# A change to a kernel

A Trainium2 kernel in raw Bass. Each change is traced through the code before it is run; then its result is given, and at the end why.

## The inputs

From the reference program:

~~~python
D_MODEL = 1024
BATCH = 1
SEQ = 2048
DEPTH = 1
DEC_BATCH = 8
DEC_SEQ = 8
PAST_LEN = 4096
PAGE_SIZE = 128
HEAD_DIM = 64
N_GROUPS = 3
WINDOWS = (128, 512, 2048)
DILATIONS = (1, 4, 16)
N_BACK = 128
HEADS_PER_GROUP = D_MODEL // 128
A_HEADS = N_GROUPS * HEADS_PER_GROUP
A_QKV = A_HEADS * HEAD_DIM
A_OUT = HEADS_PER_GROUP * HEAD_DIM
ATTN_BLOCK = 128
ATTN_SCALE = HEAD_DIM ** -0.5
B_HEADS = D_MODEL // 256
B_F_HEAD = 128
B_I_HEAD = D_MODEL // (2 * B_HEADS)
B_F = B_HEADS * B_F_HEAD
B_I = B_HEADS * B_I_HEAD
B_OUT = B_I
CHUNK = 64
IN_COLS = 3 * A_QKV + A_OUT + 2 * B_F + B_I + B_OUT + 2 * D_MODEL
EPS = 1e-6
kernel_name = 'hybrid_dilated_attn_hgrn2_decode_step'
_drawn_inputs = setup_inputs
def setup_inputs(seed: int = 0) -> dict:
    key = jax.random.key(seed)
    ks = jax.random.split(key, 20)
    def nrm(k, shape, s):
        return jax.random.normal(k, shape, jnp.float32) * s
    kv_shape = lambda g: (DEPTH, DEC_BATCH, min(WINDOWS[g], PAST_LEN), 2, HEADS_PER_GROUP, HEAD_DIM)
    return {
        'x_prompt': nrm(ks[0], (BATCH, SEQ, D_MODEL), 1.0),
        'x_sample': nrm(ks[1], (DEC_BATCH, DEC_SEQ, D_MODEL), 1.0),
        'cache_kv_g0': nrm(ks[2], kv_shape(0), 1.0),
        'cache_kv_g1': nrm(ks[3], kv_shape(1), 1.0),
        'cache_kv_g2': nrm(ks[4], kv_shape(2), 1.0),
        'state_hgrn': nrm(ks[5], (DEPTH, DEC_BATCH, B_HEADS, B_F_HEAD, B_I_HEAD), 0.3),
        'c_prompt': nrm(ks[6], (BATCH, D_MODEL), 1.0),
        'c_sample': nrm(ks[7], (DEC_BATCH, D_MODEL), 1.0),
        'norm_gain': 1.0 + nrm(ks[8], (DEPTH, D_MODEL), 0.1),
        'w_ada': nrm(ks[9], (DEPTH, D_MODEL, 3 * D_MODEL), 0.5 * D_MODEL ** -0.5),
        'b_ada': nrm(ks[10], (DEPTH, 3 * D_MODEL), 0.01),
        'w_in': nrm(ks[11], (DEPTH, D_MODEL, IN_COLS), D_MODEL ** -0.5),
        'q_norm_gain': 1.0 + nrm(ks[12], (DEPTH, HEAD_DIM), 0.1),
        'k_norm_gain': 1.0 + nrm(ks[13], (DEPTH, HEAD_DIM), 0.1),
        'hgrn_lb_logits': nrm(ks[14], (DEPTH + 1, B_F), 0.5),
        'hgrn_out_norm_gain': 1.0 + nrm(ks[15], (DEPTH, B_I_HEAD), 0.1),
        'w_branch_a': nrm(ks[16], (DEPTH, A_OUT, D_MODEL), A_OUT ** -0.5),
        'w_branch_b': nrm(ks[17], (DEPTH, B_OUT, D_MODEL), B_OUT ** -0.5),
        'w_out': nrm(ks[18], (DEPTH, D_MODEL, D_MODEL), D_MODEL ** -0.5),
    }
def setup_inputs(seed=0):
    import zlib
    import numpy as np
    out = dict(_drawn_inputs(seed))
    spreads = {}
    factors = {'cache_kv_g0': 8.0,
     'cache_kv_g1': 4.667,
     'cache_kv_g2': 25.456,
     'q_norm_gain': 8.0,
     'hgrn_out_norm_gain': 5.418}
    for name, (base, spread) in spreads.items():
        noise = np.random.default_rng([zlib.crc32(name.encode()), seed]).standard_normal(out[name].shape)
        drawn = base * np.exp(spread * noise) if base else spread * noise
        out[name] = __import__('jax').numpy.asarray(drawn.astype(out[name].dtype))
    for name, factor in factors.items():
        out[name] = (out[name] * factor).astype(out[name].dtype)
    return out
~~~

## The kernel

This version passes the check below. Parts that the changes do not touch are left out, as marked.

~~~python
from contextlib import ExitStack
import concourse.bass as bass
from concourse import mybir
ALU = mybir.AluOpType
ACT = mybir.ActivationFunctionType
F32 = mybir.dt.float32
F32R = mybir.dt.float32r
U32 = mybir.dt.uint32
AX = mybir.AxisListType
P = 128
D = 1024
KD = D // P
SEQ = 2048
SB, ST = 8, 8
NS = SB * ST
NT = SEQ + NS
G = 3
DIL = (1, 4, 16)
PAIRS = 4
HD = 64
BLK = SEQ // P
# ... lines 22 to 24 left out
CH = 512
NCH = SEQ // CH
ORow = 132
# ... lines 28 to 32 left out
        return r + 4 * P * b, 4, b > 0
    return i, 16, False
def first_signals(pool, sems):
    for sem in sems:
        pool.sem_inc(sem, 1)
def phase_input(nc, t, dr):
    DVE_KD = 5
    with ExitStack() as ctx:
        sb = lambda name, *a: ctx.enter_context(nc.sbuf_tensor("input_" + name, *a))
# ... lines 42 to 48 stand in the diff
        c_rec = sb("c_rec", [P, KD, 9], F32)
        c_act = sb("c_act", [P, KD, 9], F32)
        b_sb = sb("b_sb", [P, 24], F32)
        gain_sb = sb("gain_sb", [P, KD], F32)
        ones_d = sb("ones_d", [P, P], F32)
        w_ada = [sb(f"w_ada{i}", [P, KD, CH], F32) for i in range(2)]
        x_sb = [sb(f"x_sb{i}", [P, KD, CH], F32) for i in range(2)]
        x_sq = sb("x_sq", [P, KD, CH], F32)
        log_ms = sb("log_ms", [P, CH], F32)
        rstd = sb("rstd", [P, CH], F32)
        ada_ps, gate_ps = ps("ada_ps", [P, 56, 9], F32), ps("gate_ps", [P, 56, 9], F32)
        ss_ps = ps("ss_ps", [P, CH], F32)
        small = sem("small_loaded")
        w_in = [sem(f"w_ada_loaded{i}") for i in range(2)]
# ... lines 63 to 67 left out
        hT, mod, gate = t["hT"], t["mod"], t["gate"]
        xs = dr["xT"]
        with nc.Block() as block:
            @block.gpsimd
            def _(pool):
                first_signals(pool, sems)
            @block.sync
            def _(sp):
# ... lines 76 to 84 left out
                def load_w(c):
                    if c >= 2:
                        sp.wait_ge(ada_done, 1 + c - 1)
                    sp.dma_start(w_ada[c % 2][:, :, :], dr["w_ada"][c]).then_inc(w_in[c % 2], 16)
# ... lines 89 to 93 left out
            def _(pe):
                def sums(c):
# ... lines 96 to 101 left out
                def vectors(c):
                    pe.wait_ge(w_in[c % 2], 1 + 16 * (c // 2 + 1))
# ... lines 104 to 114 left out
            def _(act):
                act.preload_act_table_set("natural_log_exp_and_others")
                act.wait_ge(small, 1 + 64)
                act.activation(c_exp[:, :, :], c_sb[:, :, :], ACT.Exp, scale=-1.0).then_inc(c_done, 1)
# ... lines 119 to 122 left out
                def leave(nth, xn, n):
                    act.wait_ge(ss_done, 1 + nth)
                    act.wait_ge(xn_done, 1 + xn)
                    act.activation(log_ms[:, 0:n], ss_ps[:, 0:n], ACT.Ln, bias=t["eps"][:, 0:1]).then_inc(ms_done, 1)
                    act.wait_ge(ms_done, 1 + nth)
                    act.activation(rstd[:, 0:n], log_ms[:, 0:n], ACT.Exp, scale=-0.5).then_inc(r_done, 1)
# ... lines 129 to 138 left out
            def _(dve):
                dve.wait_ge(c_done, 1 + 1)
                dve.tensor_scalar(c_rec[:, :, :], c_exp[:, :, :], 1.0, None, ALU.add).then_inc(steps, 1)
                dve.wait_ge(steps, 1 + 1)
                dve.reciprocal(c_exp[:, :, :], c_rec[:, :, :]).then_inc(steps, 1)
                dve.wait_ge(steps, 1 + 2)
                dve.tensor_tensor(c_act[:, :, :], c_exp[:, :, :], c_sb[:, :, :], ALU.mult).then_inc(silu_done, 1)
                def normed(c):
                    n = CH if c < NCH else NS
                    dve.wait_ge(r_done, 1 + c + 1)
                    dve.tensor_tensor(hT[:, :, c * CH:c * CH + n], x_sb[c % 2][:, :, 0:n],
                                      rstd[:, 0:n].unsqueeze(1).broadcast_to([P, KD, n]), ALU.mult).then_inc(xn_done, 1)
# ... lines 151 to 153 left out
                dve.tensor_tensor(mod[:, :, :], ada_ps[:, 0:16, :], b_sb[:, 0:16].unsqueeze(2).broadcast_to([P, 16, 9]),
                                  ALU.add).then_inc(steps, 1)
                dve.wait_ge(steps, 1 + 3)
                dve.tensor_scalar(mod[:, 8:16, :], mod[:, 8:16, :], 1.0, None, ALU.add).then_inc(steps, 1)
                dve.wait_ge(steps, 1 + 4)
                dve.tensor_tensor(mod[:, 8:16, :], mod[:, 8:16, :], gain_sb[:, :].unsqueeze(2).broadcast_to([P, 8, 9]),
                                  ALU.mult).then_inc(mod_done, 1)
# ... lines 161 to 163 left out
                for k in range(DVE_KD):
                    dve.tensor_scalar(hT[:, k, 0:SEQ], hT[:, k, 0:SEQ], mod[:, 8 + k, 0:1], mod[:, k, 0:1],
                                      ALU.mult, ALU.add).then_inc(h_done, 1)
                per_token = lambda a: a.unsqueeze(3).broadcast_to([P, KD, SB, ST])
                split = lambda a: a.rearrange("p k (b t) -> p k b t", t=ST)
                dve.tensor_tensor(split(x_sb[0][:, :, 0:NS]), split(hT[:, :, SEQ:NT]), per_token(mod[:, 8:16, 1:9]),
                                  ALU.mult).then_inc(steps, 1)
                dve.wait_ge(steps, 1 + 5)
                dve.tensor_tensor(split(hT[:, :, SEQ:NT]), split(x_sb[0][:, :, 0:NS]), per_token(mod[:, 0:8, 1:9]),
                                  ALU.add).then_inc(h_done, 1)
# ... lines 174 to 179 stand in the diff
        sb = lambda name, *a: ctx.enter_context(nc.sbuf_tensor("attention_" + name, *a))
        ps = lambda name, *a: ctx.enter_context(nc.psum_tensor("attention_" + name, *a))
        sems = []
        def sem(name):
            sems.append(ctx.enter_context(nc.semaphore("attention_" + name)))
            return sems[-1]
        hT = t["hT"]
        w_sb = [sb(f"w_{x}", [P, KD, P], F32) for x in "qkv"]
        qk = [[sb(f"{x}T{g}", [P, NT], F32) for g in range(G)] for x in "qk"]
        v_sb = [sb(f"v{g}", [P, BLK + 1, 2, HD + 1], F32) for g in range(G)]
        dist = [sb(f"dist{g}", [P, 2, 2 * P], F32) for g in range(G)]
# ... lines 191 to 196 left out
        o_out = sb("o_out", [P, BLK, ORow], F32)
        gains = sb("gains", [P, 2], F32)
        ident, ones_h = t["ident"], sb("ones_h", [P, P], F32)
        u_ps = [ps(f"u_ps{i}", [P, CH], F32) for i in range(3)]
        ss_ps = ps("ss_ps", [P, CH], F32)
        s_ps = [ps(f"s_ps{h}", [P, 2 * P], F32) for h in range(2)]
        t_ps = ps("t_ps", [P, 4, P], F32)
        o_ps = ps("o_ps", [P, 2, HD + 1], F32)
        const_in = sem("const_loaded")
        w_in = [sem(f"w_{x}_loaded") for x in "qkv"]
        dist_in = sem("dist_loaded")
        ones_set, gain_set = sem("ones_set"), sem("gain_set")
        unit_done, sq_done, ss_done, ms_done, r_done, evac_done = (sem(n) for n in
            ("unit_done", "sq_done", "ss_done", "ms_done", "r_done", "evac_done"))
# ... lines 211 to 213 left out
        half_out = [sem(f"o_half{i}_stored") for i in range(2)]
        kv_out = sem("kv_stored")
        KV = 16 * 5
        def project_unit(pe, g, n, i):
# ... lines 218 to 222 left out
            if j == 0:
                pe.wait_ge(w_in[kind], 1 + n * 16 + 16)
# ... lines 225 to 229 left out
            elif j < NCH:
                for b in range(4):
                    lo, step, _ = block_tokens(g, 4 * j + b)
# ... lines 233 to 238 left out
            mm.then_inc(unit_done, 1)
# ... lines 240 to 246 left out
        def square_unit(act, n, i):
# ... lines 248 to 250 left out
            act.wait_ge(unit_done, 1 + n * UNITS + (i + 1))
            act.wait_ge(ss_done, 1 + n * 10 + i)
            act.activation(sq[:, 0:w], u_ps[i % 3][:, 0:w], ACT.Square).then_inc(sq_done, 1)
        def root(act, n, i):
# ... lines 255 to 261 left out
            act.activation(rstd[:, 0:w], log_ms[:, 0:w], ACT.Exp, scale=-0.5).then_inc(r_done, 1)
        def leave_unit(dve, g, n, i):
            kind, j = divmod(i, 5)
            u = u_ps[i % 3]
            if i == 0:
                dve.wait_ge(kv_out, 1 + (n - 1) * KV if not isinstance(n, int) or n > 1 else 0)
# ... lines 268 to 280 left out
        def key_range(g, i):
            lo, step, before = block_tokens(g, i)
            first = 0 if before else 1
            return lo - (0 if first else P * step), step, first
        def score(pe, g, a, i):
# ... lines 286 to 288 left out
            lo, step, _ = block_tokens(g, i)
            klo, _, first = key_range(g, i)
# ... lines 291 to 295 left out
        def turn(pe, g, a, i):
            pe.wait_ge(exp_done, 1 + a * 32 + (2 * i + 2))
            pe.wait_ge(copy_done, 1 + a * 16 + i)
            first = key_range(g, i)[2]
# ... lines 300 to 303 left out
        def weigh(pe, g, a, i):
            pe.wait_ge(copy_done, 1 + a * 16 + (i + 1))
            pe.wait_ge(o_done, 1 + a * 16 + i)
            first = key_range(g, i)[2]
# ... lines 308 to 312 left out
        def largest(dve, g, a, i):
# ... lines 314 to 318 left out
            first = key_range(g, i)[2]
# ... lines 320 to 325 left out
        def weights(act, g, a, i):
            act.wait_ge(t_done, 1 + a * 16 + i)
            first = key_range(g, i)[2]
# ... lines 329 to 332 left out
        def copy_turned(act, g, a, i):
            act.wait_ge(t_done, 1 + a * 16 + (i + 1))
            act.wait_ge(pv_done, 1 + a * 16 + i)
            first = key_range(g, i)[2]
# ... lines 337 to 400 left out
        def sp_stage(sp, g, jp, a, ng, njp, n, last):
            mg, mjp = ((ng + 1), njp) if n is not None and ng < 2 else (0, jp if n is None else njp + 1)
            load = n is not None and not last
# ... lines 404 to 420 left out
        def stages(eng, stage):
            stage(eng, None, None, None, 0, 0, 0, False)
            def pair(jp, last):
                for g in range(G):
                    ng, njp = ((g + 1), jp) if g < 2 else (0, jp + 1)
                    n = jp * 3 + (g + 1)
                    if last and g == 2:
                        ng = njp = n = None
                    stage(eng, g, jp, jp * 3 + g, ng, njp, n, last and g == 1)
# ... lines 430 to 432 left out
        with nc.Block() as block:
            @block.sync
            def _(sp):
                sp.wait_ge(ones_set, 1 + G)
                sp.dma_start(gains[:, :], dr["qk_gain"]).then_inc(const_in, 16)
                sp.dma_start(ones_h[:, :], dr["ones_h"]).then_inc(const_in, 16)
                load_distances(sp, 0, 0)
                for kind in range(3):
                    load_weights(sp, 0, 0, kind)
                stages(sp, sp_stage)
                sp.wait_ge(kv_out, 1 + 12 * KV)
                sp.wait_ge(half_out[0], 1 + 12 * 32)
                sp.wait_ge(half_out[1], 1 + 12 * 32)
            @block.gpsimd
            def _(pool):
                first_signals(pool, sems)
                for g in range(G):
                    pool.memset(v_sb[g][:, :, :, HD:HD + 1], 1.0).then_inc(ones_set, 1)
            @block.tensor
            def _(pe):
                pe.wait_ge(const_in, 1 + 32)
                pe.wait_ge(ones_set, 1 + G)
                stages(pe, lambda e, g, jp, a, ng, njp, n, last: pe_stage(e, g, a, ng, n))
            @block.scalar
            def _(act):
                act.preload_act_table_set("natural_log_exp_and_others")
                stages(act, lambda e, g, jp, a, ng, njp, n, last: act_stage(e, g, a, ng, n))
            @block.vector
            def _(dve):
                dve.wait_ge(const_in, 1 + 32)
                dve.tensor_scalar(gains[:, 0:1], gains[:, 0:1], -(HD ** -0.5), None, ALU.mult).then_inc(gain_set, 1)
                dve.wait_ge(gain_set, 1 + 1)
                stages(dve, lambda e, g, jp, a, ng, njp, n, last: dve_stage(e, g, a, ng, n))
def phase_sample(nc, t, dr):
    COLS = 3 * CH + P + 3 * ST
    GROUP_OF_BANK = (1, 2, 2, 0)
    QJ = G * HD + 2 * ST
    with ExitStack() as ctx:
        sb = lambda name, *a: ctx.enter_context(nc.sbuf_tensor("sample_" + name, *a))
        ps = lambda name, *a: ctx.enter_context(nc.psum_tensor("sample_" + name, *a))
        sems = []
        def sem(name):
            sems.append(ctx.enter_context(nc.semaphore("sample_" + name)))
            return sems[-1]
# ... lines 477 to 506 left out
        bank = lambda c: slice(c * CH, min((c + 1) * CH, COLS))
        with nc.Block() as block:
            @block.gpsimd
            def _(pool):
                first_signals(pool, sems)
            @block.sync
            def _(sp):
# ... lines 514 to 533 left out
            def _(pe):
# ... lines 535 to 577 left out
            def _(act):
                act.preload_act_table_set("natural_log_exp_and_others")
                with act.Fori(0, SB // 2) as i:
                    act.wait_ge(least_done, 1 + i + 1)
                    act.wait_ge(inv_done, 1 + i)
                    act.activation(probs[:, :], probs[:, :], ACT.Exp, scale=-1.0, bias=least[:, 0:1],
                                   accum_out=total[:, 0:1]).then_inc(exp_done, 1)
                    for r in range(4):
                        act.wait_ge(t_done, 1 + i * 4 + (r + 1))
                        act.wait_ge(pv_done, 1 + i)
                        n = 4 if r < 3 else 1
                        act.copy(probsT[:, 4 * r:4 * r + n, :], t_ps[r % 2][:, 0:n, :]).then_inc(copy_done, 1) if r < 3 else \
                            act.copy(probsT[:, 12:13, :], t_ps[1][:, 0:1, :])
                    act.copy(probsT[0:G * ST, KEYS, :], t_ps[1][0:G * ST, 1, :]).then_inc(copy_done, 1)
            @block.vector
            def _(dve):
# ... lines 594 to 624 left out
def phase_hgrn(nc, t, dr):
    with ExitStack() as ctx:
        sb = lambda name, *a: ctx.enter_context(nc.sbuf_tensor("hgrn_" + name, *a))
        ps = lambda name, *a: ctx.enter_context(nc.psum_tensor("hgrn_" + name, *a))
        sems = []
        def sem(name):
            sems.append(ctx.enter_context(nc.semaphore("hgrn_" + name)))
            return sems[-1]
        hT = t["hT"]
# ... lines 634 to 662 left out
        w_in = [sem(f"w{k}_loaded") for k in range(3)]
# ... lines 664 to 670 left out
        width = lambda j: CH if j < 4 else NS
        cols = lambda j: slice(j * CH, j * CH + width(j))
# ... lines 673 to 972 left out
        def new_states(dve, h):
# ... lines 974 to 979 left out
            for b in range(2):
                part = s_new[:, 4 * b:4 * b + 4, :]
                last = dve.tensor_tensor(part, part, l_ps[b][:, :, :], ALU.subtract)
# ... lines 983 to 1010 left out
        with nc.Block() as block:
            @block.gpsimd
            def _(pool):
                first_signals(pool, sems)
                heads(pool, pool_step)
            @block.sync
            def _(sp):
                for dst, src in ((level[:, :, :], "level"), (seq[:, :], "seq_s"), (ones_i[:, :], "ones_i"),
                                 (o_gain[:, :], "o_gain"), (lb2[:, :, :], "lb")):
                    sp.dma_start(dst, dr[src]).then_inc(const_in, 16)
                for kind in range(3):
                    sp.dma_start(w_sb[kind][:, :, :], dr["w_b"][0, kind]).then_inc(w_in[kind], 16)
                heads(sp, sp_step)
                sp.wait_ge(state_out, 1 + 16 * BH)
                sp.wait_ge(s_new_out, 1 + 16 * BH)
            @block.tensor
            def _(pe):
                pe.wait_ge(const_in, 1 + 80)
                heads(pe, pe_step)
            @block.scalar
            def _(act):
                act.preload_act_table_set("natural_log_exp_and_others")
                act.wait_ge(s["lb_steps"], 1 + 2)
                act.activation(lb_e[:, :, :], lb2[:, :, :], ACT.Exp).then_inc(s["lb_steps"], 1)
                heads(act, act_step)
            @block.vector
            def _(dve):
# ... lines 1038 to 1055 left out
def phase_join(nc, t, dr):
    UNITS = 10
    UNITS_OF_STEP = ((0,), (1,), (2,), (3, 4), (5,), (6,), (7,), (8, 9))
    SMALL, STEPS = 7, 5
    with ExitStack() as ctx:
        sb = lambda name, *a: ctx.enter_context(nc.sbuf_tensor("join_" + name, *a))
        ps = lambda name, *a: ctx.enter_context(nc.psum_tensor("join_" + name, *a))
        sems = []
        def sem(name):
            sems.append(ctx.enter_context(nc.semaphore("join_" + name)))
            return sems[-1]
        hT, oT_a, oT_b = t["hT"], t["oT_a"], t["oT_b"]
# ... lines 1068 to 1078 left out
        w_in = [sem(f"w{i}_loaded") for i in range(2)]
        diff_done, e_done, small, sums, t_done, copy_done, s_copied = (sem(n) for n in
            ("diff_done", "e_done", "small", "sums", "t_done", "copy_done", "s_copied"))
        z_done, clamp_done, eu_done, log_done, max_done, sig_done, silu_done, x_done = (sem(n) for n in
            ("z_done", "clamp_done", "eu_done", "log_done", "max_done", "sig_done", "silu_done", "x_done"))
        def cols(u):
            c = u % 5
            return slice(c * CH, c * CH + (CH if c < NCH else NS))
        def width(u):
            return CH if u % 5 < NCH else NS
# ... lines 1089 to 1096 left out
        def clamp_z(dve, n0, i, u):
            nth = i * UNITS + (n0 + u)
# ... lines 1099 to 1102 left out
        def log_z(act, n0, i, u):
            nth = i * UNITS + (n0 + u + 1)
# ... lines 1105 to 1109 left out
        def larger_z(dve, n0, i, u):
            nth = i * UNITS + (n0 + u + 1)
# ... lines 1112 to 1115 left out
        def sigmoid_z(act, n0, i, u):
            nth = i * UNITS + (n0 + u + 1)
# ... lines 1118 to 1120 left out
        def silu_z(dve, n0, i, u):
            nth = i * UNITS + (n0 + u + 1)
# ... lines 1123 to 1169 left out
        with nc.Block() as block:
            @block.gpsimd
            def _(pool):
                first_signals(pool, sems)
                with pool.Fori(0, 2) as i:
                    for u in range(UNITS):
                        apply_z(pool, 0, i, u, oT_b)
                pool.wait_ge(copy_done, 1 + BLK)
                pool.wait_ge(s_copied, 1 + 1)
                with pool.Fori(0, 2) as i:
                    for u in range(UNITS):
                        apply_z(pool, 2 * UNITS, i, u, oT_a)
            @block.sync
            def _(sp):
                w_of = lambda n: dr["w_b"][n, 3] if n < BH else dr["w_za"][n - BH]
                src = dr["sums"].rearrange("g j (b p) c -> b p (g j) c", p=P)
                sp.dma_start(w_z[0][:, :, :], w_of(0)).then_inc(w_in[0], 16)
                sp.dma_start(w_z[1][:, :, :], w_of(1)).then_inc(w_in[1], 16)
                for b in range(BLK):
                    if b >= 2:
                        sp.wait_ge(sums, 1 + STEPS * (b - 1))
                    sp.dma_start(rows[b % 2][:, :, :].rearrange("p (a h) c -> p a (h c)", h=2), src[b]).then_inc(rows_in[b % 2], 16)
                    if b in (5, 9):
                        n = b // 4 + 1
                        sp.wait_ge(z_done, 1 + 5 * (n - 1))
                        sp.dma_start(w_z[n % 2][:, :, :], w_of(n)).then_inc(w_in[n % 2], 16)
                for n in range(4, 8):
                    sp.wait_ge(z_done, 1 + 5 * (n - 1))
                    sp.dma_start(w_z[n % 2][:, :, :], w_of(n)).then_inc(w_in[n % 2], 16)
            @block.tensor
            def _(pe):
                with pe.Fori(0, 2) as i:
                    for j in range(8):
                        for u in UNITS_OF_STEP[j]:
                            project_z(pe, 0, i, u, 16)
                        if j:
                            turn(pe, i, j - 1)
                    turn(pe, i, 7)
                with pe.Fori(0, 2) as i:
                    for u in range(UNITS):
                        project_z(pe, 2 * UNITS, i, u, 48)
            @block.scalar
            def _(act):
                act.preload_act_table_set("natural_log_exp_and_others")
                with act.Fori(0, 2) as i:
                    for j in range(8):
                        act.wait_ge(diff_done, 1 + i * 8 + (j + 1))
                        act.activation(wgt[:, :], wgt[:, :], ACT.Exp).then_inc(e_done, 1)
# ... lines 1218 to 1229 left out
            def _(dve):
                dve.tensor_copy(oT_a[:, :, SEQ:NT], t["oT_s"][:, :, :]).then_inc(s_copied, 1)
                with dve.Fori(0, 2) as i:
# ... lines 1233 to 1243 left out
                with dve.Fori(0, 2) as i:
# ... lines 1245 to 1248 left out
                        larger_z(dve, 2 * UNITS, i, u)
                    silu_z(dve, 2 * UNITS, i, UNITS - 1)
def phase_merge(nc, t, dr):
    UNITS = 10
    with ExitStack() as ctx:
        sb = lambda name, *a: ctx.enter_context(nc.sbuf_tensor("merge_" + name, *a))
        ps = lambda name, *a: ctx.enter_context(nc.psum_tensor("merge_" + name, *a))
        sems = []
# ... lines 1257 to 1277 stand in the diff
            def _(pool):
                first_signals(pool, sems)
            @block.sync
            def _(sp):
                load(sp, 0, 0)
                load(sp, 1, 1)
                def iteration(i, last):
                    for u in range(UNITS):
                        sp.wait_ge(m_done, 1 + i * UNITS + (u + 1))
                        sp.dma_start(dr["merged"][i * 2 + u // 5, :, cols(u)], out[u % 2][:, 0:width(u)]) \
                          .then_inc(stored[u % 2], 16)
                        if u % 5 == 4 and not last:
                            load(sp, i * 2 + (u // 5 + 2), u // 5)
                with sp.Fori(0, 3) as i:
                    iteration(i, False)
                iteration(3, True)
                for b in range(2):
                    sp.wait_ge(stored[b], 1 + 4 * 5 * 16)
            @block.tensor
# ... lines 1297 to 1337 stand in the diff
def phase_output(nc, t, dr):
    HALF = KD // 2
    with ExitStack() as ctx:
        sb = lambda name, *a: ctx.enter_context(nc.sbuf_tensor("output_" + name, *a))
        ps = lambda name, *a: ctx.enter_context(nc.psum_tensor("output_" + name, *a))
        sems = []
        def sem(name):
            sems.append(ctx.enter_context(nc.semaphore("output_" + name)))
            return sems[-1]
        gate = t["gate"]
        m_raw = [sb(f"m_raw{i}", [P, HALF, CH], F32) for i in range(2)]
        m_high, m_low = sb("m_high", [P, KD, NT], F32R), sb("m_low", [P, KD, NT], F32R)
        w_raw = [sb(f"w_raw{i}", [P, KD, P], F32) for i in range(2)]
        w_high = [sb(f"w_high{i}", [P, KD, P], F32R) for i in range(2)]
        w_low = [sb(f"w_low{i}", [P, KD, P], F32R) for i in range(2)]
        y_sb = [sb(f"y{i}", [P, NT], F32) for i in range(2)]
        gated = sb("gated", [P, NS], F32)
        gate_c = sb("gate_c", [P, 9], F32)
        banks = [ps(f"bank{i}", [P, CH], F32) for i in range(5)]
        m_in = [sem(f"m{i}_loaded") for i in range(2)]
        w_in = [sem(f"w{i}_loaded") for i in range(2)]
        x_in = [sem(f"x{i}_loaded") for i in range(2)]
        stored = [sem(f"y{i}_stored") for i in range(2)]
        m_high_done, m_low_done, w_high_done, w_low_done = (sem(n) for n in
            ("m_high_done", "m_low_done", "w_high_done", "w_low_done"))
        mm_done, y_done, gc_done, g_done = sem("mm_done"), sem("y_done"), sem("gc_done"), sem("g_done")
        width = lambda u: CH if u < NCH else NS
        cols = lambda u: slice(u * CH, u * CH + width(u))
        def tiles(eng, tile):
            tile(eng, 0, 0, 0, True, False)
# ... lines 1368 to 1373 left out
        def merged_high(act, u):
            for b, nth, k, c, n in halves_of(u):
                act.wait_ge(m_in[b], 1 + 16 * (nth + 1))
                act.copy(m_high[:, k, c], m_raw[b][:, :, 0:n]).then_inc(m_high_done, 1)
        def merged_low(dve, u):
            for b, nth, k, c, n in halves_of(u):
                dve.wait_ge(m_high_done, 1 + 2 * nth + (b + 1))
                dve.tensor_tensor(m_low[:, k, c], m_raw[b][:, :, 0:n], m_high[:, k, c], ALU.subtract) \
                   .then_inc(m_low_done, 1)
        def weights_high(act, m, b, nth):
            act.wait_ge(w_in[b], 1 + nth * 16 + 16)
            if not isinstance(m, int) or m >= 2:
                act.wait_ge(mm_done, 1 + m * 5 - 5)
            act.copy(w_high[b][:, :, :], w_raw[b][:, :, :]).then_inc(w_high_done, 1)
        def weights_low(dve, m, b):
            dve.wait_ge(w_high_done, 1 + m + 1)
            dve.tensor_tensor(w_low[b][:, :, :], w_raw[b][:, :, :], w_high[b][:, :, :], ALU.subtract) \
               .then_inc(w_low_done, 1)
        def pe_tile(pe, m, b, nth, first, last):
            pe.wait_ge(w_low_done, 1 + m + 1)
            for u in range(5):
                bank = banks[u][:, 0:width(u)]
                if not first:
                    pe.wait_ge(y_done, 1 + m * 5 + (u - 4))
                if first:
                    pe.wait_ge(m_low_done, 1 + 2 * (u + 1))
                for k in range(KD):
                    high, low = m_high[:, k, cols(u)], m_low[:, k, cols(u)]
                    pe.matmul(bank, w_high[b][:, k, :], high, start=(k == 0), stop=False)
                    pe.matmul(bank, w_high[b][:, k, :], low, start=False, stop=False)
                    mm = pe.matmul(bank, w_low[b][:, k, :], high, start=False, stop=(k == KD - 1))
                mm.then_inc(mm_done, 1)
        def act_tile(act, m, b, nth, first, last):
            if first:
                weights_high(act, 0, 0, 0)
                for u in range(5):
                    merged_high(act, u)
                weights_high(act, 1, 1, 0)
            elif not last:
                weights_high(act, m + 1, 1 - b, nth if b == 0 else nth + 1)
            act.wait_ge(y_done, 1 + m * 5 + 5)
            act.dma_start(dr["yT"][m], y_sb[b][:, :]).then_inc(stored[b], 16)
        def dve_tile(dve, m, b, nth, first, last):
# ... lines 1417 to 1419 left out
            dve.wait_ge(x_in[b], 1 + nth * 16 + 16)
            dve.wait_ge(g_done, 1 + m)
            dve.tensor_copy(gate_c[:, :], gate[:, bass.ds(m, 1), :].rearrange("p a c -> p (a c)")).then_inc(gc_done, 1)
            dve.wait_ge(gc_done, 1 + m + 1)
            for u in range(5):
                y, bank = y_sb[b][:, cols(u)], banks[u]
# ... lines 1426 to 1430 left out
                if u < NCH:
                    dve.scalar_tensor_tensor(out=y, in0=bank[:, :], scalar=gate_c[:, 0:1], in1=y,
                                             op0=ALU.mult, op1=ALU.add).then_inc(y_done, 1)
                else:
                    dve.tensor_tensor(gated[:, :].rearrange("p (b t) -> p b t", t=ST),
                                      bank[:, 0:NS].rearrange("p (b t) -> p b t", t=ST),
                                      gate_c[:, 1:9].unsqueeze(2).broadcast_to([P, SB, ST]), ALU.mult).then_inc(g_done, 1)
                    dve.wait_ge(g_done, 1 + m + 1)
                    dve.tensor_tensor(y, gated[:, :], y, ALU.add).then_inc(y_done, 1)
        def load_weights(sp, m, b):
            if not isinstance(m, int):
                sp.wait_ge(w_low_done, 1 + m - 1)
            sp.dma_start(w_raw[b][:, :, :], dr["w_o"][m]).then_inc(w_in[b], 16)
        def load_x(sp, m, b, nth):
            if not isinstance(m, int):
                sp.wait_ge(stored[b], 1 + nth * 16)
            sp.dma_start(y_sb[b][:, :], dr["xT"][:, m, :]).then_inc(x_in[b], 16)
        with nc.Block() as block:
            @block.gpsimd
            def _(pool):
                first_signals(pool, sems)
            @block.sync
            def _(sp):
                load_weights(sp, 0, 0)
                for u in range(5):
                    for b, nth, k, c, n in halves_of(u):
                        if nth:
                            sp.wait_ge(m_low_done, 1 + 2 * nth + (b - 1))
                        sp.dma_start(m_raw[b][:, :, 0:n], dr["merged"].rearrange("k p t -> p k t")[:, k, c]).then_inc(m_in[b], 16)
                    if u == 0:
                        load_x(sp, 0, 0, 0)
                load_weights(sp, 1, 1)
                load_x(sp, 1, 1, 0)
                with sp.Fori(0, 3) as i:
                    for b in range(2):
                        load_weights(sp, i * 2 + (b + 2), b)
                        load_x(sp, i * 2 + (b + 2), b, i + 1)
            @block.tensor
            def _(pe):
                tiles(pe, pe_tile)
            @block.scalar
            def _(act):
                act.preload_act_table_set("natural_log_exp_and_others")
                tiles(act, act_tile)
                for b in range(2):
                    act.wait_ge(stored[b], 1 + 64)
            @block.vector
            def _(dve):
                tiles(dve, dve_tile)
def decoder_step(nc, dr):
    with ExitStack() as whole:
        t = {}
        def keep(ctx, name, shape):
            t[name] = ctx.enter_context(nc.sbuf_tensor(name, shape, F32))
# ... lines 1485 to 1487 left out
        const_in = whole.enter_context(nc.semaphore("const_loaded"))
        with nc.Block() as block:
            @block.sync
            def _(sp):
                sp.dma_start(t["ident"][:, :], dr["ident"]).then_inc(const_in, 16)
                sp.dma_start(t["eps"][:, :], dr["eps"]).then_inc(const_in, 16)
                sp.wait_ge(const_in, 32)
        with ExitStack() as ctx:
            keep(ctx, "mod", [P, 16, 9])
# ... lines 1497 to 1502 stand in the diff
            phase_hgrn(nc, t, dr)
            keep(ctx, "oT_a", [P, PAIRS, NT])
            phase_join(nc, t, dr)
            phase_merge(nc, t, dr)
        phase_output(nc, t, dr)
BIG = 1.0e30
def _tables(np):
    c = {}
# ... lines 1511 to 1513 left out
    half = np.arange(P) // HD
    c["ones_h"] = (half[:, None] == half[None, :]).astype(np.float32) / HD
    c["ones_i"] = np.full((P, P), 1.0 / P, np.float32)
    slopes = (2.0 ** (-8.0 * (np.arange(24) + 1) / 24)).astype(np.float32).reshape(G, 8)
    delta = np.arange(P)[:, None] + P - np.arange(2 * P)[None, :]
    dist = np.empty((PAIRS, G, P, 2, 2 * P), np.float32)
    for g in range(G):
# ... lines 1521 to 1555 left out
def kernel(x_prompt, x_sample, cache_kv_g0, cache_kv_g1, cache_kv_g2, state_hgrn, c_prompt, c_sample,
# ... lines 1557 to 1568 left out
    keys.append(kv[1].reshape(SB, P, 4, 2, CH).transpose(0, 2, 1, 3, 4))
    keys.append(kv[2].reshape(SB, P, 16, 2, CH)[:, :, :8].transpose(0, 2, 1, 3, 4))
    keys.append(kv[0].reshape(SB, 1, P, 2, CH))
    keys = np.concatenate(keys, axis=1)
    ins = {
        "xT": x.T.reshape(KD, P, NT).transpose(1, 0, 2),
# ... lines 1575 to 1578 left out
        "w_qkv": w[0:36].reshape(3, G, PAIRS, P, KD, P).transpose(2, 1, 0, 3, 4, 5),
        "w_za": w[36:40],
        "w_b": w[40:56].reshape(4, BH, P, KD, P).transpose(1, 0, 2, 3, 4),
        "w_g": w[56:72].reshape(2, 8, P, KD, P).transpose(1, 0, 2, 3, 4),
        "w_br": np.stack([tiles(A(w_branch_a)[0]), tiles(A(w_branch_b)[0])], axis=1),
# ... lines 1584 to 1587 left out
        "kT_c": keys[:, :, :, 0].reshape(SB, KEYS * P, 4, P).transpose(0, 3, 2, 1),
        "v_c": keys[:, :, :, 1].transpose(0, 2, 1, 3),
        "state": A(state_hgrn)[0].transpose(1, 2, 0, 3),
    }
    ins.update(_tables(np))
    outs = {
        "yT": (8, P, NT), "kT_p0": (4, P, P), "kT_p1": (4, P, 512), "kT_p2": (4, P, SEQ),
        "v_p0": (4, P, 1, 2, 65), "v_p1": (4, P, 4, 2, 65), "v_p2": (4, P, 16, 2, 65),
        "kT_s0": (4, P, NS), "kT_s1": (4, P, NS), "kT_s2": (4, P, NS),
# ... lines 1597 to 1603 stand in the diff
        arrays["in_" + name] = np.ascontiguousarray(a)
        dr[name] = nc.dram_tensor("in_" + name, a.shape, mybir.dt.from_np(a.dtype), kind="ExternalInput").ap()
    for name, shape in outs.items():
        dr[name] = nc.dram_tensor("out_" + name, shape, F32, kind="ExternalOutput").ap()
    for name, shape in scratch.items():
        dr[name] = nc.dram_tensor("scratch_" + name, shape, F32).ap()
    decoder_step(nc, dr)
    r = run(nc, [arrays], core_ids=[0]).results[0]
    o = {name: r["out_" + name] for name in outs}
    y = o["yT"].transpose(2, 0, 1).reshape(NT, D)
    head = lambda a: a.reshape(1, -1, 8, HD)
    kv_p, kv_s = [], []
    for g, W in enumerate((P, 512, SEQ)):
# ... lines 1617 to 1619 left out
        kv_p.append(np.stack([k.reshape(1, 1, W, 8, HD), v.reshape(1, 1, W, 8, HD)], axis=3))
        k = o[f"kT_s{g}"].transpose(2, 0, 1).reshape(1, SB, ST, 8, HD)
        v = o[f"v_s{g}"].transpose(1, 0, 2).reshape(1, SB, ST, 8, HD)
        kv_s.append(np.stack([k, v], axis=3))
    return (y[:SEQ].reshape(1, SEQ, D), y[SEQ:].reshape(SB, ST, D), *kv_p,
            o["state_p"].reshape(1, 1, BH, P, P), *kv_s, o["state_s"].transpose(2, 0, 1, 3).reshape(1, SB, BH, P, P))
~~~

## The check

Each version is built for the chip and then run in the instruction-level simulator with its race detector on. The run must end, and the outputs must be finite and agree with the reference within bounds. A version can fail by a data race, a semaphore race, a deadlock, NaN or inf, wrong values, a read of memory that it has not written, or a refusal by the build. The simulator fills memory that was never written with NaN and refuses most reads of bytes that still belong to an earlier tile. The race detector takes semaphore waits and drains, with what follows from them, as order. Queue order serves between TensorE's matmuls and transposes, except in the row-tile case below; on another engine it does not order a compute instruction's write after an earlier compute instruction's read, whatever the distance. It also counts as data races, when nothing orders them, two engines on one PSUM bank and 32-partition quadrant, reads included; two matmuls from different row tiles of one tiling mode into one bank and quadrant; and two Pool instructions in which different Q7 cores both read or both write the same 16 partitions, the cores being counted from each operand's start partition. A wait on an engine's compute instruction covers its earlier compute instructions. Most reads of SBUF or PSUM bytes last written under another tensor's name are refused, padding included.

## Change 1, to the kernel above

~~~diff
--- before.py
+++ after.py
@@ -42,7 +42,7 @@
         ps = lambda name, *a: ctx.enter_context(nc.psum_tensor("input_" + name, *a))
         sems = []
         def sem(name):
-            sems.append(ctx.enter_context(nc.semaphore("input_" + name)))
+            sems.append(nc.alloc_semaphore(name="input_" + name))
             return sems[-1]
         c_sb = sb("c_sb", [P, KD, 9], F32)
         c_exp = sb("c_exp", [P, KD, 9], F32)
@@ -174,6 +174,150 @@
                 dve.wait_ge(ada_done, 1 + 6)
                 dve.tensor_tensor(gate[:, :, :], gate_ps[:, 0:8, :], b_sb[:, 16:24].unsqueeze(2).broadcast_to([P, 8, 9]),
                                   ALU.add).then_inc(steps, 1)
+        with nc.Block() as block:
+            @block.gpsimd
+            def _(pool):
+                nc.clear_and_free_semaphores(sems)
+def phase_gates(nc, t, dr):
+    TILES = 16
+    with ExitStack() as ctx:
+        sb = lambda name, *a: ctx.enter_context(nc.sbuf_tensor("gates_" + name, *a))
+        ps = lambda name, *a: ctx.enter_context(nc.psum_tensor("gates_" + name, *a))
+        sems = []
+        def sem(name):
+            sems.append(nc.alloc_semaphore(name="gates_" + name))
+            return sems[-1]
+        hT = t["hT"]
+        WIDTHS = ((CH, CH), (CH, CH, NS))
+        LO, COLS = (0, SEQ // 2), (SEQ // 2, SEQ // 2 + NS)
+        h_high, h_low = sb("h_high", [P, KD, COLS[1]], F32R), sb("h_low", [P, KD, COLS[1]], F32R)
+        w_raw = [sb(f"w_raw{i}", [P, KD, P], F32) for i in range(2)]
+        w_high = [sb(f"w_high{i}", [P, KD, P], F32R) for i in range(2)]
+        w_low = [sb(f"w_low{i}", [P, KD, P], F32R) for i in range(2)]
+        out = [sb(f"out{i}", [P, COLS[1]], F32) for i in range(2)]
+        banks = [[ps(f"bank{i}_{u}", [P, CH], F32) for u in range(3)] for i in range(2)]
+        w_in = [sem(f"w_raw{i}_loaded") for i in range(2)]
+        stored = [sem(f"out{i}_stored") for i in range(2)]
+        h_high_done, h_low_done, w_high_done, w_low_done, unit_done, e_done, one_done, sig_done = (sem(n) for n in
+            ("h_high_done", "h_low_done", "w_high_done", "w_low_done", "unit_done", "e_done", "one_done", "sig_done"))
+        def units(half, n):
+            return n * 2 if half == 0 else (n - TILES) * 3 + 2 * TILES
+        def all_tiles(eng, tile):
+            def pair(half, i, first=False, last=False):
+                for b in range(2):
+                    tile(eng, half, i, b, first and b == 0, last and b == 1)
+            pair(0, 0, first=True)
+            with eng.Fori(1, TILES // 2) as i:
+                pair(0, i)
+            with eng.Fori(TILES // 2, TILES - 1) as i:
+                pair(1, i)
+            pair(1, TILES - 1, last=True)
+        def split_w_high(act, half, n, b, nth):
+            act.wait_ge(w_in[b], 1 + nth * 16 + 16)
+            if not isinstance(n, int) or n >= 2:
+                act.wait_ge(unit_done, 1 + units(half, n - 1))
+            act.copy(w_high[b][:, :, :], w_raw[b][:, :, :]).then_inc(w_high_done, 1)
+        def split_w_low(dve, n, b):
+            dve.wait_ge(w_high_done, 1 + n + 1)
+            dve.tensor_tensor(w_low[b][:, :, :], w_raw[b][:, :, :], w_high[b][:, :, :], ALU.subtract).then_inc(w_low_done, 1)
+        def pe_tile(pe, half, i, b, first, last):
+            n = i * 2 + b
+            pe.wait_ge(w_low_done, 1 + n + 1)
+            if not first:
+                pe.wait_ge(e_done, 1 + units(half, n - 1) + (half == 1 and b == 0))
+            for u, w in enumerate(WIDTHS[half]):
+                pe.wait_ge(h_low_done, 1 + 2 * half + (u + 1))
+                bank, c = banks[b][u][:, 0:w], slice(u * CH, u * CH + w)
+                for k in range(KD):
+                    pe.matmul(bank, w_high[b][:, k, :], h_high[:, k, c], start=(k == 0), stop=False)
+                    pe.matmul(bank, w_high[b][:, k, :], h_low[:, k, c], start=False, stop=False)
+                    mm = pe.matmul(bank, w_low[b][:, k, :], h_high[:, k, c], start=False, stop=(k == KD - 1))
+                mm.then_inc(unit_done, 1)
+        def act_tile(act, half, i, b, first, last):
+            n = i * 2 + b
+            if not last:
+                split_w_high(act, half, n + 1, 1 - b, i + b)
+            act.wait_ge(stored[b], 1 + i * 16)
+            for u, w in enumerate(WIDTHS[half]):
+                act.wait_ge(unit_done, 1 + units(half, n) + (u + 1))
+                act.activation(out[b][:, u * CH:u * CH + w], banks[b][u][:, 0:w], ACT.Exp, scale=-1.0).then_inc(e_done, 1)
+        def dve_tile(dve, half, i, b, first, last):
+            n = i * 2 + b
+            if not last:
+                split_w_low(dve, n + 1, 1 - b)
+            for u, w in enumerate(WIDTHS[half]):
+                nth, e = units(half, n) + (u + 1), out[b][:, u * CH:u * CH + w]
+                dve.wait_ge(e_done, 1 + nth)
+                dve.tensor_scalar(e, e, 1.0, None, ALU.add).then_inc(one_done, 1)
+                dve.wait_ge(one_done, 1 + nth)
+                dve.reciprocal(e, e).then_inc(sig_done, 1)
+        def split_h_high(act, half):
+            for u, w in enumerate(WIDTHS[half]):
+                if half:
+                    act.wait_ge(unit_done, 1 + 2 * TILES)
+                act.copy(h_high[:, :, u * CH:u * CH + w], hT[:, :, LO[half] + u * CH:LO[half] + u * CH + w]) \
+                   .then_inc(h_high_done, 1)
+        def split_h_low(dve, half):
+            for u, w in enumerate(WIDTHS[half]):
+                dve.wait_ge(h_high_done, 1 + 2 * half + (u + 1))
+                c = slice(u * CH, u * CH + w)
+                dve.tensor_tensor(h_low[:, :, c], hT[:, :, LO[half] + u * CH:LO[half] + u * CH + w], h_high[:, :, c],
+                                  ALU.subtract).then_inc(h_low_done, 1)
+        def with_h(eng, split, tile):
+            def pair(half, i, last=False):
+                for b in range(2):
+                    tile(eng, half, i, b, False, last and b == 1)
+            split(eng, 0)
+            with eng.Fori(0, TILES // 2) as i:
+                pair(0, i)
+            split(eng, 1)
+            with eng.Fori(TILES // 2, TILES - 1) as i:
+                pair(1, i)
+            pair(1, TILES - 1, last=True)
+        def load(sp, tile, n, b):
+            if not isinstance(n, int) or n >= 2:
+                sp.wait_ge(w_low_done, 1 + n - 1)
+            sp.dma_start(w_raw[b][:, :, :], dr["w_g"][tile, b]).then_inc(w_in[b], 16)
+        def store(sp, half, tile, n, b):
+            sp.wait_ge(sig_done, 1 + units(half, n + 1))
+            sp.dma_start(dr["gates"][b, tile, :, LO[half]:LO[half] + COLS[half]], out[b][:, 0:COLS[half]]).then_inc(stored[b], 16)
+        with nc.Block() as block:
+            @block.gpsimd
+            def _(pool):
+                first_signals(pool, sems)
+            @block.sync
+            def _(sp):
+                for b in range(2):
+                    load(sp, 0, b, b)
+                for half in range(2):
+                    with sp.Fori(0, TILES // 2 - 1) as i:
+                        for b in range(2):
+                            load(sp, i + 1, i * 2 + (half * TILES + 2 + b), b)
+                        for b in range(2):
+                            store(sp, half, i, i * 2 + (half * TILES + b), b)
+                    if half == 0:
+                        for b in range(2):
+                            load(sp, 0, TILES + b, b)
+                    for b in range(2):
+                        store(sp, half, TILES // 2 - 1, half * TILES + TILES - 2 + b, b)
+                for b in range(2):
+                    sp.wait_ge(stored[b], 1 + 16 * TILES)
+            @block.tensor
+            def _(pe):
+                all_tiles(pe, pe_tile)
+            @block.scalar
+            def _(act):
+                act.preload_act_table_set("natural_log_exp_and_others")
+                split_w_high(act, 0, 0, 0, 0)
+                with_h(act, split_h_high, act_tile)
+            @block.vector
+            def _(dve):
+                split_w_low(dve, 0, 0)
+                with_h(dve, split_h_low, dve_tile)
+        with nc.Block() as block:
+            @block.gpsimd
+            def _(pool):
+                nc.clear_and_free_semaphores(sems)
 def phase_attention(nc, t, dr):
     UNITS = 15
     with ExitStack() as ctx:
@@ -1257,21 +1401,19 @@
         def sem(name):
             sems.append(ctx.enter_context(nc.semaphore("merge_" + name)))
             return sems[-1]
-        hT = t["hT"]
         branch = (t["oT_a"], t["oT_b"])
-        w_g = [sb(f"w_g{i}", [P, 2, KD, P], F32) for i in range(2)]
+        gates = [sb(f"gates{i}", [P, 2, NT], F32) for i in range(2)]
         w_br = [sb(f"w_br{i}", [P, 2, 4, P], F32) for i in range(2)]
-        gates, prod = sb("gates", [P, 2, CH], F32), sb("prod", [P, 2, CH], F32)
+        prod = sb("prod", [P, 2, CH], F32)
         out = [sb(f"out{i}", [P, CH], F32) for i in range(2)]
-        banks = [ps(f"banks{i}", [P, 4, CH], F32) for i in range(2)]
+        banks = [ps(f"banks{i}", [P, 2, CH], F32) for i in range(2)]
         w_in = [sem(f"w{i}_loaded") for i in range(2)]
         stored = [sem(f"out{i}_stored") for i in range(2)]
-        g_done, br_done, e_done, one_done, rec_done, prod_done, m_done = (sem(n) for n in
-            ("g_done", "br_done", "e_done", "one_done", "rec_done", "prod_done", "m_done"))
+        br_done, prod_done, m_done = sem("br_done"), sem("prod_done"), sem("m_done")
         cols = lambda u: slice(u % 5 * CH, u % 5 * CH + width(u))
         width = lambda u: CH if u % 5 < NCH else NS
         def load(sp, tile, b):
-            sp.dma_start(w_g[b][:, :, :, :], dr["w_g"][tile].rearrange("a p k c -> p a k c")).then_inc(w_in[b], 16)
+            sp.dma_start(gates[b][:, :, :], dr["gates"][:, tile].rearrange("a p t -> p a t")).then_inc(w_in[b], 16)
             sp.dma_start(w_br[b][:, :, :, :], dr["w_br"][tile].rearrange("a p k c -> p a k c")).then_inc(w_in[b], 16)
         with nc.Block() as block:
             @block.gpsimd
@@ -1297,41 +1439,23 @@
             def _(pe):
                 with pe.Fori(0, 4) as i:
                     for u in range(UNITS):
-                        pe.wait_ge(m_done, 1 + i * UNITS + max(u - 1, 0))
+                        pe.wait_ge(prod_done, 1 + i * UNITS + max(u - 1, 0))
                         if u % 5 == 0:
                             pe.wait_ge(w_in[u // 5], 1 + i * 32 + 32)
                         for a in range(2):
-                            for k in range(KD):
-                                mm = pe.matmul(banks[u % 2][:, a, 0:width(u)], w_g[u // 5][:, a, k, :], hT[:, k, cols(u)],
-                                               start=(k == 0), stop=(k == KD - 1))
-                        mm.then_inc(g_done, 1)
-                        for a in range(2):
                             for k in range(4):
-                                mm = pe.matmul(banks[u % 2][:, 2 + a, 0:width(u)], w_br[u // 5][:, a, k, :],
+                                mm = pe.matmul(banks[u % 2][:, a, 0:width(u)], w_br[u // 5][:, a, k, :],
                                                branch[a][:, k, cols(u)], start=(k == 0), stop=(k == 3))
                         mm.then_inc(br_done, 1)
-            @block.scalar
-            def _(act):
-                act.preload_act_table_set("natural_log_exp_and_others")
-                with act.Fori(0, 4) as i:
-                    for u in range(UNITS):
-                        act.wait_ge(g_done, 1 + i * UNITS + (u + 1))
-                        act.wait_ge(prod_done, 1 + i * UNITS + u)
-                        act.activation(gates[:, :, 0:width(u)], banks[u % 2][:, 0:2, 0:width(u)], ACT.Exp, scale=-1.0) \
-                            .then_inc(e_done, 1)
             @block.vector
             def _(dve):
                 with dve.Fori(0, 4) as i:
                     for u in range(UNITS):
                         nth, w = i * UNITS + (u + 1), width(u)
-                        g = gates[:, :, 0:w]
-                        dve.wait_ge(e_done, 1 + nth)
-                        dve.tensor_scalar(g, g, 1.0, None, ALU.add).then_inc(one_done, 1)
-                        dve.wait_ge(one_done, 1 + nth)
-                        dve.reciprocal(g, g).then_inc(rec_done, 1)
-                        dve.wait_ge(rec_done, 1 + nth)
                         dve.wait_ge(br_done, 1 + nth)
-                        dve.tensor_tensor(prod[:, :, 0:w], banks[u % 2][:, 2:4, 0:w], g, ALU.mult).then_inc(prod_done, 1)
+                        dve.wait_ge(m_done, 1 + i * UNITS + u)
+                        dve.tensor_tensor(prod[:, :, 0:w], banks[u % 2][:, :, 0:w], gates[u // 5][:, :, cols(u)],
+                                          ALU.mult).then_inc(prod_done, 1)
                         dve.wait_ge(prod_done, 1 + nth)
                         dve.wait_ge(stored[u % 2], 1 + i * 80 + 16 * (u // 2))
                         dve.tensor_tensor(out[u % 2][:, 0:w], prod[:, 0, 0:w], prod[:, 1, 0:w], ALU.add).then_inc(m_done, 1)
@@ -1497,6 +1621,7 @@
             keep(ctx, "oT_s", [P, PAIRS, NS])
             keep(ctx, "hT", [P, KD, NT])
             phase_input(nc, t, dr)
+            phase_gates(nc, t, dr)
             phase_attention(nc, t, dr)
             phase_sample(nc, t, dr)
             keep(ctx, "oT_b", [P, BH, NT])
@@ -1597,7 +1722,7 @@
         "v_s0": (4, NS, P), "v_s1": (4, NS, P), "v_s2": (4, NS, P),
         "state_p": (BH, P, P), "state_s": (BH, P, SB, P),
     }
-    scratch = {"sums": (G, PAIRS, SEQ, ORow), "qT_s": (PAIRS, G, P, NS), "merged": (8, P, NT)}
+    scratch = {"gates": (2, 8, P, NT), "sums": (G, PAIRS, SEQ, ORow), "qT_s": (PAIRS, G, P, NS), "merged": (8, P, NT)}
     nc = bacc.Bacc("TRN2", target_bir_lowering=False, num_devices=1)
     arrays, dr = {}, {}
     for name, a in ins.items():
~~~

### Trace

1. The diff in order.
   - `phase_input`: semaphores come from `nc.alloc_semaphore`, and a trailing Block runs `clear_and_free_semaphores(sems)` on Pool.
   - New `phase_gates`: SBUF `h_high/h_low`, `w_raw/w_high/w_low`, `out`; six PSUM banks; 12 semaphores; DRAM `gates`.
   - `phase_merge`: `w_g`, the gate matmuls and the whole scalar block go. `gates[2]` is loaded from DRAM, `banks` shrink to `[P, 2, CH]`, and the PE and DVE waits change.
   - `decoder_step` calls the new phase after the input phase, and `scratch` gains `gates`.

2. Semaphore clearing. Could a clear meet a live wait? It sits in its own Block after the working Block. Phases already hand over `hT` with no semaphore, so the Block boundary orders all engines. In gates, SP ends with `stored[b] >= 1 + 256`; each buffer gets 8 + 8 stores, exactly 256. The last `w_in` increments are waited on by ACT. The input phase's DMAs are waited on by consumers where printed; its other waits are left out. The next `first_signals` follows the clear on Pool, and other engines are past another Block boundary.

3. Space. Gates phase: `hT` 67584, h pair 69632, `w_raw` 8192, high and low weights 16384, `out` 8704, about 2.5 KB small: near 173 KB, under 208 KiB. PSUM uses 6 banks of 2 KiB. Merge: `hT` 67584, two branches 67584, `gates` 33792, `w_br` 8192, `prod` and `out` 8192, small tensors: near 188 KB of about 208 KiB. Merge PSUM is 4 banks.

4. Weight loads. `w_g` is `[tile, a, P, KD, P]`; `dr["w_g"][tile, b]` gives flat n = 2·tile + b. `load` for n waits `w_low_done >= n`, that is tiles 0..n-1-1 = n-2 inclusive plus the base 1. Half 0, i=0: loads n=2, 3 wait for 2, 3. Boundary: n=16 waits 16, meaning 15 low splits, through tile 14. The low split of that buffer waits for its high split, so both readers are finished.

5. High and low splits. `split_w_high(act, half, n + 1, 1 - b, i + b)`: n=0 waits `w_in[1] >= 17`; n=1 waits `w_in[0] >= 33`; n=15 waits `w_in[0] >= 1+8*16+16`, the ninth load. Reuse of `w_high[1-b]` needs tile n-1's matmuls: `units(half, n)` is 0 at n=0, 30 at n=15 (tiles 0..14), 32 at n=16 and 35 at n=17. All match. `w_low` inherits this through `w_high_done >= n+2`.

6. PE bank reuse. Tile n overwrites the banks of tile n-2. The wait is `units(half, n-1) + (half == 1 and b == 0)`. n=2: 2, tile 0 complete. n=16: units(1,15) = 29, plus 1 = 30, tiles 0..14 complete. Is the third bank of n=16 safe? It is unused before. n=17: 32, through tile 15. n=18: 35+1 = 36, one unit of tile 17 beyond need. Could that extra one deadlock? ACT reaches tile 17's first exp after the split of tile 18, which needs `unit_done` 35 and an already loaded buffer; neither depends on PE tile 18. n=30: 71+1 likewise. The extra count only delays.

7. h halves. `h_low_done` waits are 2, 3, then 4, 5, 6; increments are 2 then 3. In half 1 ACT waits `unit_done >= 33`, so all 32 half-0 units have read `h_high` and `h_low`. DVE writes `h_low` after `h_high_done`, carrying that order. Columns: 1024+1024..2112 goes into local 1024..1088, equal to the tensor width. `h_low_done` also covers `h_high` for PE, and `w_low_done` covers `w_high`.

8. `out` reuse. ACT tile i waits `stored[b] >= 1 + 16i`, i earlier stores. Exp, add, reciprocal and DMA are chained by `e_done`, `one_done`, `sig_done`. Store n waits `units(half, n+1)`: n=15 gives 32, n=16 gives 35, n=31 gives 80. Half 0 stores only the 1024 columns written. The later exp follows the store, which follows the reciprocal.

9. Does SP's order stall? At i=0 it loads 2 and 3 before storing 0 and 1. Load 3 needs the low split of tile 1, done in `dve_tile` 0 before its units. ACT tile 2 needs store 0, which SP reaches without anything from tile 2. At the half change, loads 16 and 17 need low splits 14 and 15, and split 15 occurs in DVE tile 14. Stores 14 and 15 follow, then ACT tile 16 sees `1 + 128`. Final loop counts are 7 plus 1 pairs per half on SP, and 8 per half elsewhere.

10. Numerics and legality. The high/low F32R scheme with three products matches the one in `phase_output`; accumulation runs start to stop alone in its bank, each at most 512 fp32. The sigmoid is exp, add, reciprocal as in the removed merge code. Each DVE operation has at most one PSUM input, and Pool touches no PSUM.

11. Merge PE. Wait `prod_done >= 1 + 10i + max(u-1, 0)`. u=2 needs product 0: count 1. u=9 needs product 7: count 8. u=0 of i=1 needs 9 and has 10. Banks hold only branch results now, and `prod` is their only reader, so moving from `m_done` to `prod_done` leaves no reader unguarded. PE writes the other pair of banks while DVE reads one.

12. Merge DVE. `br_done >= 1 + nth` brings PE's `w_in[u // 5] >= 1 + 32i + 32`, covering both loads, so `gates` has landed. The full sum of two DMAs is awaited. `m_done >= 1 + 10i + u` protects `prod` from the preceding add's read. The reload happens after `m_done` for u=4 or u=9, past the product that reads `gates[u // 5]` and the matmuls on `w_br`. Tile i*2 + u//5 and columns u%5*512 agree with the layout `[a, tile, P, NT]`. A register index in dim 1 already appears in `dr["xT"][:, m, :]`.

13. The removed scalar block owned `g_done` and `prod_done` waits and raised `e_done`; no remaining printed line of merge waits on the names removed there. DRAM `gates` is fully written, columns 0..1024 and 1024..2112 for 8 tiles and both a, before merge.

14. The riskiest new access is PE's first write of tile 16 into banks of tile 14, closed by 29 + 1 = 30 on `e_done`. The remaining doubt is how the explicit semaphore clear is judged against hidden input-phase lines. No fault is found, and a pass is forecast.

Verdict before the run: it passes the check (chance of passing: 84 in 100).

### Result

The version failed with a semaphore race.

~~~text
SemaphoreRace: PE (I-642) increments semaphore 109:gates_unit_done from 1 to 2 and is not ordered after Activation (I-1204)'s wait for it >= 1, which can be met by Pool (I-491) (incremented it to 1) and also by this update: on hardware the wait may pass after either.
~~~

## Trying a fix

`split_w_high` skips its `unit_done` wait only for Python integers below 2. In `with_h`, `pair(0, i)` passes a register, so the split of tile 1 waits for 1 + `units(0, 0)` = 1, which Pool's first signal alone meets. PE's first unit raises 1 to 2 after waiting only on `w_low_done` and `h_low_done`. Pool signals both before `unit_done`, so the increment follows neither ACT's wait nor Pool's signal. PE's tile 1 has the same slip: it waits `e_done` >= 1, while ACT's first exp follows only Pool's `unit_done` signal, one earlier than `e_done`. PE must therefore start after Pool's last signal, `sig_done`. One wait there orders both counters; skipping ACT's trivial wait would leave `e_done` open. In merge, PE's first `prod_done` wait already orders that counter.

~~~diff
--- before.py
+++ after.py
@@ -305,4 +305,5 @@
             @block.tensor
             def _(pe):
+                pe.wait_ge(sig_done, 1)
                 all_tiles(pe, pe_tile)
             @block.scalar
~~~

Pool signals `sig_done` last, so PE's new wait covers its signals on `unit_done` and `e_done`. PE's first increment follows it, and ACT's first exp follows that increment. DVE first raises `sig_done` after this exp, so the new wait has no race and no deadlock of its own. No count or space changes. What remains is a hidden fault later in the gates or merge phase, or in the explicit clears; the recount of reuse and counts found none. Chance of passing: 86 in 100.

The patched version passed the check.

The run confirms that the wait on `sig_done` removes the reported race; it does not show that `e_done` would have been reported, and the patched version was not run on a chip. The change is kept whole; PE's first matmul already waited for the eighth of Pool's twelve signals, through `w_low_done`, and now waits for the twelfth. The added wait guards no data and only quiets the check. "PE must therefore start after Pool's last signal" is too strong for `unit_done` and `e_done` alone: a wait for `e_done` >= 1 there would cover both counters, but it would leave SP's wait for `sig_done` >= 3 open.

## Why change 1 failed

The rule, settled from the tools' source: an increment that a wait did not count is safe when ordered after the wait, or after the increments that the wait counted; it races when ordered after neither and it can meet the wait in place of one that the wait counted.

Before the change the printed merge phase was covered: PE's first wait was on `m_done`, the last name in `sems`. In attention, PE's wait for `ones_set` >= 1 + G takes in memsets that follow `first_signals`. The new gates phase has no such wait.

On a chip the race looks harmless: tile 1's high split has no earlier reader of `w_high[1]`, and a late Pool signal only lengthens the later waits. The checker alone objects.

The trace in hindsight. Step 5 passed the fault: it listed "is 0 at n=0" among the waits and concluded "All match". It checked that each count was large enough for reuse of the buffer. It did not ask who else could bring `unit_done` to 1.

Step 2 looked mainly at the clear and never compared `first_signals` with the first waits. Step 6 began at n=2 and skipped PE's `e_done` wait for 1 at tile 1, which has the same shape. Step 14 put the remaining doubt on the semaphore clear, which the message does not name. The counts for space, buffer reuse and the half change hold up on recount, and the patched version passed with them unchanged.

To carry over. Where one engine gives every semaphore a starting 1, check every wait that counts this 1, and first those for exactly 1, whether a register loop index produces it on its first trip or a plain integer does, as in PE's `e_done` wait at tile 1. Each increment that the wait did not count, and that can meet it in place of one that it counted, the starting signal among them, must be ordered after the wait, or after the increments that it counted.
